# A change to a kernel

A Trainium2 kernel in raw Bass. Each change is traced through the code before it is run; then its result is given, and at the end why.

## The inputs

From the reference program:

~~~python
D_MODEL = 1024
BATCH = 1
SEQ = 256
DEPTH = 2
D_RNN = D_MODEL
N_LRU_BLOCKS = 8
LRU_BLOCK = D_RNN // N_LRU_BLOCKS
CONV_WIDTH = 4
CONV_PAD_LEFT = 1
LRU_C = 8.0
HEAD_DIM = 64
HEADS_PER_GROUP = 4
WINDOWS = (128, 512, 2048)
DILATIONS = (1, 4, 16)
N_GROUPS = len(WINDOWS)
N_ATT_HEADS = N_GROUPS * HEADS_PER_GROUP
ATT_WIDTH = N_ATT_HEADS * HEAD_DIM
ATT_OUT = HEADS_PER_GROUP * HEAD_DIM
ROT_DIM = HEAD_DIM // 4
ROPE_THETA = 500000.0
BAND_BLOCK = 64
N_BRANCHES = 2
IN_WIDTH = 2 * D_RNN + 3 * ATT_WIDTH + N_BRANCHES * D_MODEL
D_FF = 2816
N_EXPERTS = 8
TOP_K = 2
D_EXPERT = 3584
N_DENSE = (DEPTH + 1) // 2
N_MOE = DEPTH // 2
RMS_EPS = 1e-6
kernel_name = "hybrid_rglru_dilated_attn_moe_encoder"
_drawn_inputs = setup_inputs
def setup_inputs(seed: int = 0) -> dict:
    key = jax.random.key(seed)
    ks = jax.random.split(key, 24)
    f32 = jnp.float32
    def nrm(k, shape, fan_in):
        return jax.random.normal(k, shape, f32) * (fan_in ** -0.5)
    u = jax.random.uniform(ks[10], (DEPTH, 2, D_RNN), f32, 0.9, 0.999)
    a0 = u ** (1.0 / LRU_C)
    lru_lambda = jnp.log(a0) - jnp.log1p(-a0)
    return {
        "x": jax.random.normal(ks[0], (BATCH, SEQ, D_MODEL), f32),
        "norm_mix_g": 1.0 + 0.02 * jax.random.normal(ks[1], (DEPTH, D_MODEL), f32),
        "w_in": nrm(ks[2], (DEPTH, D_MODEL, IN_WIDTH), D_MODEL),
        "conv_w": nrm(ks[3], (DEPTH, CONV_WIDTH, D_RNN), CONV_WIDTH),
        "conv_b": 0.02 * jax.random.normal(ks[4], (DEPTH, D_RNN), f32),
        "w_rgate": nrm(ks[5], (DEPTH, 2, N_LRU_BLOCKS, LRU_BLOCK, LRU_BLOCK), LRU_BLOCK),
        "b_rgate": 0.02 * jax.random.normal(ks[6], (DEPTH, 2, D_RNN), f32),
        "w_igate": nrm(ks[7], (DEPTH, 2, N_LRU_BLOCKS, LRU_BLOCK, LRU_BLOCK), LRU_BLOCK),
        "b_igate": 0.02 * jax.random.normal(ks[8], (DEPTH, 2, D_RNN), f32),
        "lru_lambda": lru_lambda,
        "w_proj_lru": nrm(ks[11], (DEPTH, D_RNN, D_MODEL), D_RNN),
        "w_proj_att": nrm(ks[12], (DEPTH, ATT_OUT, D_MODEL), ATT_OUT),
        "w_out": nrm(ks[13], (DEPTH, D_MODEL, D_MODEL), D_MODEL),
        "norm_ffn_g": 1.0 + 0.02 * jax.random.normal(ks[14], (DEPTH, D_MODEL), f32),
        "w_dense_gate": nrm(ks[15], (N_DENSE, D_MODEL, D_FF), D_MODEL),
        "w_dense_up": nrm(ks[16], (N_DENSE, D_MODEL, D_FF), D_MODEL),
        "w_dense_down": nrm(ks[17], (N_DENSE, D_FF, D_MODEL), D_FF),
        "w_router": nrm(ks[18], (N_MOE, D_MODEL, N_EXPERTS), D_MODEL),
        "w_exp_gate": nrm(ks[19], (N_MOE, N_EXPERTS, D_MODEL, D_EXPERT), D_MODEL),
        "w_exp_up": nrm(ks[20], (N_MOE, N_EXPERTS, D_MODEL, D_EXPERT), D_MODEL),
        "w_exp_down": nrm(ks[21], (N_MOE, N_EXPERTS, D_EXPERT, D_MODEL), D_EXPERT),
        "final_norm_g": 1.0 + 0.02 * jax.random.normal(ks[22], (D_MODEL,), f32),
    }
def setup_inputs(seed=0):
    import zlib
    import numpy as np
    out = dict(_drawn_inputs(seed))
    spreads = {}
    factors = {'b_rgate': 3.326, 'b_igate': 2.945, 'final_norm_g': 2.824}
    for name, (base, spread) in spreads.items():
        noise = np.random.default_rng([zlib.crc32(name.encode()), seed]).standard_normal(out[name].shape)
        drawn = base * np.exp(spread * noise) if base else spread * noise
        out[name] = __import__('jax').numpy.asarray(drawn.astype(out[name].dtype))
    for name, factor in factors.items():
        out[name] = (out[name] * factor).astype(out[name].dtype)
    return out
~~~

## The kernel

This version passes the check below. Parts that the changes do not touch are left out, as marked.

~~~python
from contextlib import ExitStack
import numpy as np
import concourse.bass as bass
from concourse import mybir
F32 = mybir.dt.float32
F32R = mybir.dt.float32r
I32 = mybir.dt.int32
ALU = mybir.AluOpType
ACT = mybir.ActivationFunctionType
AX = mybir.AxisListType
P = 128
D = 1024
KT = D // P
T = 256
TB = T // P
DEPTH = 2
CB = 512
HEADS, SLOTS, GROUPS, DH = 12, 4, 3, 64
QK = 2 * HEADS * DH
VW = HEADS * DH
WINDOWS, DILATIONS = (128, 512, 2048), (1, 4, 16)
UNITS = TB * SLOTS
F_DENSE, F_EXP, EXPERTS = 2816, 3584, 8
EPS = 1e-6
SCALE = DH ** -0.5
NEG = -1e30
PART = 2048
HALF = PART // 2
R = 6
H = 4
LAG = 3
SPARE = (LAG + 1) // 2
MIXER = ([(("x", n), "n", i) for i in range(2) for n in range(2)]
# ... lines 34 to 38 left out
DSTEPS = F_DENSE // CB
ESTEPS = F_EXP // CB
E_PARTS = 6 * ESTEPS
NPASS_TOKENS = P
def dense_order():
    out = []
    for c in range(DSTEPS + 1):
        kind, parts = ("n", 2) if c < DSTEPS else ("h", 1)
        step = [((w, c), kind, i) for w in ("gate", "up") for i in range(parts)]
        out += sorted(step, key=lambda part: part[2]) if c == 0 else step
        if c:
            out += [(("down", c - 1, n), "n", 0) for n in range(2)]
    return out[:-1] + [(("down", DSTEPS, 0), "s", 0)] + out[-1:]
def expert_order():
    out = []
    for c in range(ESTEPS):
        out += [("gate", c), ("up", c)]
        if 0 < c < ESTEPS - 2:
            out += [("down", c - 1)]
    return out + [("down", c) for c in range(ESTEPS - 3, ESTEPS)]
def schedule():
    steps = []
    def norm_half(k, n):
        steps.extend([("xg", k, n), ("sq", k, n)])
# ... lines 63 to 65 left out
    for L in range(DEPTH):
        side = {}
        def at(gap, *what):
            side.setdefault(gap, []).extend(what)
# ... lines 70 to 92 left out
        at(16, ("ty", 0))
        at(18, ("ty", 1))
        at(19, ("tq", 0), ("tq", 1))
        at(19.5, ("tq", 2), ("tq", 3))
        at(20, ("tq", 4), ("tq", 5), ("evac", ("g1", 0)))
        for i in range(UNITS + 3):
            stages = [("ap", i - 2), ("as", i), ("av", i - 3), ("aq", i - 2), ("am", i)]
            at(20.5 + i / 2, *(s for s in stages if 0 <= s[1] < UNITS))
        at(21, ("evac", ("g1", 1)), ("lf", 0))
        at(22, ("lf", 1))
        at(23, ("evac", ("g0", 0)), ("lf", 2))
        at(24, ("lf", 3))
        at(25, ("evac", ("g0", 1)))
# ... lines 106 to 151 left out
STEPS = schedule()
def tables():
    half_at, last_half, pair, freed, kinds = {}, {}, {}, {}, {}
    uses, ring = [0, 0, 0], {2: 0, 3: 1}
    todo = []
    for L in range(DEPTH):
# ... lines 158 to 160 left out
    for j, (key, kind, i, width) in enumerate(todo):
# ... lines 162 to 169 left out
                    p = ring[width] % width
                    ring[width] += 1
                pair[key].append(p)
                freed[key].append(uses[p])
                uses[p] += TB
    turn, n = {}, 0
    count = {"tn": 2, "tx": 2, "ty": 2, "tq": 1, "ap": 1, "aq": 1, "av": 1, "ta": 1, "tm": 2, "th": 2}
    for s in STEPS:
        if s[0] in count:
            turn[s] = n
            n += count[s[0]]
    return half_at, last_half, pair, freed, kinds, turn, n, 2 * len(todo)
HALF_AT, LAST_HALF, PAIR, FREED, KIND, TURN, N_TURN, N_HALF = tables()
STATIC_PARTS = N_HALF // 2
TOTAL_PARTS = STATIC_PARTS + EXPERTS * E_PARTS
assert E_PARTS % R == 0 and (2 * E_PARTS) % H == 0
C_ID, C_IOTA, C_BEFORE, C_ONES = 0, P, 2 * P, 3 * P
C_MASK = 4 * P
C_COS = C_MASK + TB * GROUPS * T
C_SIN = C_COS + TB * 8
C_LOW = C_SIN + TB * 8
C_END = C_LOW + EXPERTS * EXPERTS
V_CONVW = 0
V_CONVB = V_CONVW + DEPTH * 4 * KT
V_BR = V_CONVB + DEPTH * KT
V_BI = V_BR + DEPTH * 2 * KT
V_LAM = V_BI + DEPTH * 2 * KT
V_ROUTER = V_LAM + DEPTH * 2 * KT
V_END = V_ROUTER + KT * EXPERTS
E_AT = {key: 4 * i for i, key in enumerate(expert_order())}
E_HALVES = 2 * E_PARTS
AT_COMBINE = [E_AT["up", 0] + 2 + 4 * i for i in range(4)]
AT_SLOT = E_AT["down", 0] + 6
AT_SELECT = AT_SLOT + 2
AT_HID = [E_AT["up", c + 1] for c in range(ESTEPS - 2)] + [E_AT["down", c] for c in
                                                          range(ESTEPS - 3, ESTEPS - 1)]
AT_GATHER = [E_AT["down", ESTEPS - 2] + 2 + j for j in range(2)]
E_USE = {what: n for n, (_, what) in enumerate(sorted(
    [(h, ("combine", i)) for i, h in enumerate(AT_COMBINE)] + [(AT_SLOT, ("slot", 0))]
    + [(h, ("hid", c)) for c, h in enumerate(AT_HID)] + [(h, ("gather", j)) for j, h in enumerate(AT_GATHER)]))}
E_TURNS = len(E_USE)
assert E_TURNS % 2 == 0
def build(nc, stream, gates_w, x_in, norms, consts_in, vecs_in, out):
    with ExitStack() as ctx:
        def keep(name, shape, dt=F32, into=ctx):
            return into.enter_context(nc.sbuf_tensor(name, shape, dt))
        def sem(name):
            return ctx.enter_context(nc.semaphore(name))
# ... lines 218 to 227 left out
        NC = DEPTH * 2 * KT
        rate = keep("rate", [P, 3, NC])
        small = keep("small", [P, 64])
        with ExitStack() as m:
            wg = keep("wg", [P, 2, 2, KT, P], into=m)
        with ExitStack() as m:
            sm = keep("sm", [P, 2, GROUPS * T], into=m)
            pt = [keep("pt0", [P, 2 * GROUPS, P], into=m)]
            att = keep("att", [P, TB, T], into=m)
            with ExitStack() as m2:
                pt.append(keep("pt1", [P, 2 * GROUPS, P], into=m2))
            att_hi = keep("att_hi", [P, 2, T], F32R, m)
            att_lo = keep("att_lo", [P, 2, T], F32R, m)
        keep("wg_place", [P, 4 * KT * P])
        arena = ExitStack()
        with arena:
            qk = keep("qk", [P, TB, QK], into=arena)
# ... lines 245 to 289 left out
        bank = [ctx.enter_context(nc.psum_tensor(f"bank{i}", [P, CB], F32)) for i in range(4)]
        mid = ctx.enter_context(nc.psum_tensor("mid", [P, 2, CB], F32))
        turn = [ctx.enter_context(nc.psum_tensor(f"turn{i}", [P, CB], F32)) for i in range(2)]
        def acc(p, b):
            return mid[:, b, :] if p == 2 else bank[2 * p + b][:, :]
        ident = const[:, C_ID:C_ID + P]
        iota = const[:, C_IOTA:C_IOTA + P]
        before = const[:, C_BEFORE:C_BEFORE + P]
# ... lines 298 to 325 left out
        turned = sem("turned")
        turn_hi = sem("turn_hi")
        turn_free = [sem(f"turn_free{i}") for i in range(2)]
        chain = sem("vector_chain")
# ... lines 330 to 338 left out
        mid_free = sem("mid_free")
# ... lines 340 to 351 left out
        p_ready = sem("probs_ready")
# ... lines 353 to 377 left out
        def product_done(eng, key):
            eng.wait_ge(used, LAST_HALF[key])
        def bank_full(eng, idx):
            eng.wait_ge(turned, idx + 1)
        def bank_read(eng, idx):
            eng.wait_ge(turn_free[idx % 2], idx // 2 + 1)
        def split_hi(act, h, e=0):
            part = h // 2
            if h == 0:
                act.wait_ge(first_landed, 16)
            elif h % 2 == 0 or h == 1:
                act.wait_ge(landed[part % R], 16 * (part // R + 1) + e * (16 * E_PARTS // R))
            if h >= H:
                act.wait_ge(used, h - H + 1 + e * 2 * E_PARTS)
            lo = (h % 2) * HALF
            nc.scalar.activation(w_hi[:, h % H, :], raw[:, part % R, lo:lo + HALF],
                                 ACT.Copy).then_inc(hi_ready, 1)
        def split_lo(dve, h, e=0):
            part = h // 2
            lo = (h % 2) * HALF
            dve.wait_ge(hi_ready, h + 1 + e * 2 * E_PARTS)
            nc.vector.tensor_tensor(w_lo[:, h % H, :], raw[:, part % R, lo:lo + HALF],
                                    w_hi[:, h % H, :].bitcast(F32), ALU.subtract).then_inc(lo_ready, 1)
        def mm3(out_, s_hi, s_lo, wh, wl, start, stop):
            nc.tensor.matmul(out_, s_hi, wh, start=start, stop=False)
            nc.tensor.matmul(out_, s_hi, wl, start=False, stop=False)
            return nc.tensor.matmul(out_, s_lo, wh, start=False, stop=stop)
        def half_of(key, part):
            return HALF_AT[key, part]
        def scans_done(L, d, hf):
            return (L * 2 + d) * KT + 4 * (hf + 1)
        def evac_value(key, n=0):
            return FREED[key][n] + TB
        def evacuated(eng, key, n=0):
            eng.wait_ge(pair_free[PAIR[key][n]], evac_value(key, n))
        def mid_before(L, use):
            lru = min(use, 8)
            at_ = use - lru
            return L * 16 + use, L * (8 * 4 + 8) + 4 * lru + at_
        def xslice(n):
            return slice(n * CB, (n + 1) * CB)
        def x_done(eng, k, n, b):
            L = (k - 1) // 2
            if k == 0:
                eng.wait_ge(s_x[n], 16)
                return
            if k % 2:
                key = (L, ("out", n))
            else:
                key = (L, ("down", DSTEPS, 0) if n == 0 else ("down", DSTEPS - 1, 1))
            eng.wait_ge(pair_free[PAIR[key][0]], FREED[key][0] + b + 1)
# ... lines 429 to 433 left out
            def load(slot_, part):
                sp.dma_start(raw[:, slot_, :], stream[part, :, :]).then_inc(landed[slot_], 16)
            def load_x(n):
                sp.dma_start(x[:, :, xslice(n)], x_in.rearrange("(b p) d -> p b d", p=P)[:, :, xslice(n)]
                             ).then_inc(s_x[n], 16)
            def load_first_gain(n):
                sp.dma_start(gain[:, xslice(n)], norms[0:1, xslice(n)].to_broadcast([P, CB])
                             ).then_inc(s_gain0[n], 16)
# ... lines 442 to 470 left out
        def _(pool):
            def load_gain(k):
                pool.dma_start(gain[:, :], norms[k:k + 1, :].to_broadcast([P, D])).then_inc(s_gain, 16)
            pool.wait_ge(s_x[1], 16)
            pool.dma_start(wg[:, :, :, :, :].rearrange("p a b n d -> p (a b n d)"),
                           gates_w[0, :, :]).then_inc(s_wg, 16)
            for s in STEPS:
# ... lines 478 to 484 left out
                elif s[0] == "la":
                    _, L, d, hf = s
                    n = slice(4 * hf, 4 * hf + 4)
                    pool.wait_ge(mid_free, mid_before(L, d * 4 + 2 * hf + 1)[1] + 4)
                    nc.gpsimd.tensor_tensor(ig[:, n, :], ig[:, n, :], xc[:, n, :],
                                            ALU.mult).then_inc(ix_ready, 1)
                elif s[0] == "rope":
                    L = s[1]
# ... lines 493 to 497 left out
                    NH = QK // DH
# ... lines 499 to 502 left out
                    W = TB * NH * 8
# ... lines 504 to 512 left out
        def _(act):
# ... lines 514 to 516 left out
            def turn_high(dst, src, idx):
                bank_full(act, idx)
                nc.scalar.activation(dst, src, ACT.Copy).then_inc(turn_hi, 1)
                hi[0] += 1
            ahead = [0]
            def split_half():
                split_hi(act, ahead[0])
                ahead[0] += 1
            def square(k, n, b, place, ready=sq_sum):
                if n == 0 and b == 0 and k:
                    act.wait_ge(ms_ready, k)
                nc.scalar.activation(place, x[:, b, xslice(n)], ACT.Square,
                                     accum_out=ss[:, n, b:b + 1]).then_inc(ready, 1)
            def deviation(k):
                act.wait_ge(ms_ready, k + 1)
                nc.scalar.activation(sd, ms, ACT.Sqrt).then_inc(sd_ready, 1)
            for s in STEPS:
# ... lines 534 to 604 left out
                elif kind == "ty":
                    _, L, c = s
                    for k in range(2):
# ... lines 608 to 610 left out
                        nc.scalar.activation(gy[:, n:n + 2, :],
                                             turn[idx % 2][:, :].rearrange("p (n t) -> p n t", n=2),
                                             ACT.Gelu_apprx_tanh).then_inc(turn_free[idx % 2], 1)
                elif kind == "lg":
                    _, L, d, pr = s
                    act.wait_ge(mid_full, mid_before(L, d * 4 + pr)[0] + 1)
                    if L or d:
                        act.wait_ge(scanned, scans_done(L, d - 1, pr // 2))
                    for q in range(2):
                        n = 2 * pr + q
                        for g, (dst, bias) in enumerate(((rg, b_r), (ig, b_i))):
                            nc.scalar.activation(dst[:, n, :], mid[:, q, g * T:(g + 1) * T], ACT.Sigmoid,
                                                 bias=bias[:, L, d, n:n + 1]).then_inc(mid_free, 1)
                elif kind == "la":
                    _, L, d, hf = s
# ... lines 626 to 628 left out
                    else:
                        act.wait_ge(scanned, 4 * k)
                    act.wait_ge(mid_free, mid_before(L, d * 4 + 2 * hf + 1)[1] + 4)
                    for q in range(4):
                        n = 4 * hf + q
# ... lines 634 to 649 left out
                elif kind == "lf":
                    _, L, pr = s
                    act.wait_ge(lru_full, 4 * L + pr + 1)
                    nc.scalar.activation(lru_hi[:, 2 * pr:2 * pr + 2, :], gy[:, 2 * pr:2 * pr + 2, :],
                                         ACT.Copy).then_inc(lru_hi_ready, 1)
                elif kind == "tq" and s[2] % 2 == 0:
# ... lines 656 to 658 left out
                    nc.scalar.activation(qkT[:, s[2], :, :],
                                         turn[idx % 2][:, :].rearrange("p (a t) -> p a t", a=2),
                                         ACT.Copy).then_inc(turn_free[idx % 2], 1)
                elif kind == "am":
                    _, L, u = s
                    k = 8 * L + u
                    act.wait_ge(nm_ready, k + 1)
                    nc.scalar.activation(sm[:, u % 2, :], sm[:, u % 2, :], ACT.Exp,
                                         bias=nm[:, u % 2:u % 2 + 1], scale=SCALE,
                                         accum_out=rs[:, u % 2:u % 2 + 1]).then_inc(p_ready, 1)
                elif kind == "ap":
                    idx = TURN[s]
                    bank_full(act, idx)
                    nc.scalar.activation(pt[s[2] % 2][:, 0:4, :],
                                         turn[idx % 2][:, :].rearrange("p (a t) -> p a t", a=4),
                                         ACT.Copy).then_inc(turn_free[idx % 2], 1)
                elif kind == "ta":
                    turn_high(att_hi[:, :, :],
                              turn[TURN[s] % 2][:, :].rearrange("p (a t) -> p a t", a=2), TURN[s])
                elif kind == "tm":
# ... lines 679 to 698 left out
            def experts(pas):
                t0 = T0 + pas * (2 + EXPERTS * E_TURNS + 4)
                h0 = H0 + pas * EXPERTS * E_HALVES
                def full(idx, e):
                    act.wait_ge(turned, idx + 1 + e * E_TURNS)
                def gather_hi(first, j, e):
                    full(first + j, e)
                    nc.scalar.activation(g_hi[:, 4 * j:4 * j + 4, :],
                                         turn[(first + j) % 2][:, :].rearrange("p (k t) -> p k t", k=4),
                                         ACT.Copy).then_inc(g_hi_ready, 1)
                def output_hi(n, e):
                    act.wait_ge(used, h0 + e * E_HALVES)
                    nc.scalar.activation(y_hi[:, xslice(n)], mid[:, n, :], ACT.Copy).then_inc(y_hi_ready, 1)
                for j in range(2):
                    gather_hi(t0, j, 0)
# ... lines 714 to 747 left out
        def _(pe):
            def turn_bank(idx):
                if idx >= 2:
                    pe.wait_ge(turn_free[idx % 2], idx // 2)
                return turn[idx % 2]
# ... lines 753 to 779 left out
            for s in STEPS:
# ... lines 781 to 825 left out
                elif kind == "lg":
                    _, L, d, pr = s
                    uses, frees = mid_before(L, d * 4 + pr)
                    if frees:
                        pe.wait_ge(mid_free, frees)
                    pe.wait_ge(xc_ready, KT * L + 2 * pr + 2)
                    pe.wait_ge(s_wg, 16 * (L + 1))
                    for q in range(2):
# ... lines 834 to 846 left out
                            ins = nc.tensor.transpose(t_[:, a * T + b * P:a * T + (b + 1) * P],
                                                      qk[:, b, o:o + P], ident)
                    ins.then_inc(turned, 1)
                elif kind == "as":
                    _, L, u = s
                    b, sl = u // SLOTS, u % SLOTS
                    uses, frees = mid_before(L, 8 + u)
                    pe.wait_ge(mid_free, frees)
                    if u == 0:
                        for j in range(4, 6):
                            bank_read(pe, TURN[("tq", L, j)])
                    flat = mid[:, :, :].rearrange("p a c -> p (a c)")
                    for g in range(GROUPS):
                        head = g * SLOTS + sl
                        o = DH * (head % 2)
                        ins = nc.tensor.matmul(flat[:, g * T:(g + 1) * T],
                                               qkT[o:o + DH, head // 2, 0, b * P:(b + 1) * P],
                                               qkT[o:o + DH, head // 2, 1, :], start=True, stop=True)
                    ins.then_inc(mid_full, 1)
                elif kind in ("ap", "aq"):
                    _, L, u = s
                    pe.wait_ge(p_ready, 8 * L + u + 1)
                    t_ = turn_bank(TURN[s])
                    for k, c in enumerate(range(4) if kind == "ap" else range(4, 2 * GROUPS)):
                        ins = nc.tensor.transpose(t_[:, k * P:(k + 1) * P], sm[:, u % 2, c * P:(c + 1) * P],
                                                  ident)
                    ins.then_inc(turned, 1)
                elif kind == "av":
                    _, L, u = s
                    b, sl = u // SLOTS, u % SLOTS
                    for part in ("ap", "aq"):
                        bank_read(pe, TURN[(part, L, u)])
                    idx = TURN[s]
                    t_ = turn_bank(idx)
                    for i in range(2 * GROUPS):
                        g, kb = i // 2, i % 2
                        o = (g * SLOTS + sl) * DH
                        ins = nc.tensor.matmul(t_[:, 0:DH], pt[u % 2][:, i, :], v[:, kb, o:o + DH],
                                               start=i == 0, stop=i == 2 * GROUPS - 1)
                    ins.then_inc(turned, 1)
                elif kind == "ta":
                    _, L = s
                    for u in range(6, 8):
                        bank_read(pe, TURN[("av", L, u)])
                    idx = TURN[s]
# ... lines 892 to 939 left out
            nc.tensor.matmul(bank[0][:, 0:EXPERTS], ones, mask[:, 1, :], start=False,
                             stop=True).then_inc(rank_full, 1)
            def wait_turn(idx, e):
                pe.wait_ge(turn_free[idx % 2], idx // 2 + e * (E_TURNS // 2))
                return turn[idx % 2]
            def read_out(idx, e):
                pe.wait_ge(turn_free[idx % 2], idx // 2 + 1 + e * (E_TURNS // 2))
            def gather(idx, j, e):
                t_ = wait_turn(idx + j, e)
                for k in range(4):
                    kt = 4 * j + k
                    for i, (src, b) in enumerate([(s_, b) for b in range(TB) for s_ in (xn_hi, xn_lo)]):
                        ins = nc.tensor.matmul(t_[:, k * P:(k + 1) * P], src[:, b, kt * P:(kt + 1) * P],
                                               sel[:, b, :], start=i == 0, stop=i == 2 * TB - 1)
                ins.then_inc(turned, 1)
            def combine(idx, i, e):
                b, n = i // 2, i % 2
                t_ = wait_turn(idx, e)
                nc.tensor.matmul(t_[:, :], selT[:, b * P:(b + 1) * P], y_hi[:, xslice(n)],
                                 start=True, stop=False)
                nc.tensor.matmul(t_[:, :], selT[:, b * P:(b + 1) * P], y_lo[:, xslice(n)],
                                 start=False, stop=True).then_inc(turned, 1)
            def experts(pas):
                g0 = pas * (EXPERTS + 1)
# ... lines 964 to 1026 left out
        def _(dve):
            links = [0]
            hi = [0]
            def link(ins):
                ins.then_inc(chain, 1)
                links[0] += 1
                dve.wait_ge(chain, links[0])
            def turn_low(dst, dst_hi, src, idx):
                hi[0] += 1
                dve.wait_ge(turn_hi, hi[0])
                nc.vector.tensor_tensor(dst, src, dst_hi.bitcast(F32),
                                        ALU.subtract).then_inc(turn_free[idx % 2], 1)
            def inverse_deviation(k):
                if k < 2 * DEPTH:
                    dve.wait_ge(sq_sum, 4 * (k + 1))
                link(nc.vector.tensor_tensor(ms, ss[:, 0, :], ss[:, 1, :], ALU.add))
                nc.vector.tensor_scalar(ms, ms, 1.0 / D, EPS, ALU.mult, ALU.add).then_inc(ms_ready, 1)
                dve.wait_ge(sd_ready, k + 1)
                nc.vector.reciprocal(rstd, sd).then_inc(rstd_ready, 1)
                dve.wait_ge(rstd_ready, k + 1)
            def rates(stage):
                r0, r1, r2 = rate[:, 0, :], rate[:, 1, :], rate[:, 2, :]
                TERMS = 9
# ... lines 1050 to 1076 left out
            def split_half():
                split_lo(dve, ahead[0])
                ahead[0] += 1
            last_sum = {}
            for s in STEPS:
# ... lines 1082 to 1172 left out
                elif kind == "tx":
                    _, L, c = s
                    for k in range(2):
                        idx = TURN[s] + k
                        n = 4 * c + 2 * k
                        bank_full(dve, idx)
                        nc.vector.tensor_copy(xT[:, n:n + 2, 1:T + 1],
                                              turn[idx % 2][:, :].rearrange("p (n t) -> p n t", n=2)
                                              ).then_inc(turn_free[idx % 2], 1)
                elif kind == "conv":
                    _, L, pr = s
                    bank_read(dve, TURN[("tx", L, pr // 2)] + pr % 2)
                    for q in range(2):
                        n = 2 * pr + q
# ... lines 1187 to 1234 left out
                elif kind == "lf":
                    _, L, pr = s
                    dve.wait_ge(scanned, scans_done(L, 1, 1))
                    for i in range(2):
                        bank_read(dve, TURN[("ty", L, 1)] + i)
                    y2 = gy[:, 2 * pr:2 * pr + 2, :]
                    nc.vector.tensor_tensor(y2, xT[:, 2 * pr:2 * pr + 2, 0:T], y2,
                                            ALU.mult).then_inc(lru_full, 1)
                    dve.wait_ge(lru_hi_ready, 4 * L + pr + 1)
                    nc.vector.tensor_tensor(lru_lo[:, 2 * pr:2 * pr + 2, :], y2,
                                            lru_hi[:, 2 * pr:2 * pr + 2, :].bitcast(F32),
                                            ALU.subtract).then_inc(lru_ready, 1)
                elif kind == "tq" and s[2] % 2 == 1:
# ... lines 1248 to 1250 left out
                    nc.vector.tensor_copy(qkT[:, s[2], :, :],
                                          turn[idx % 2][:, :].rearrange("p (a t) -> p a t", a=2)
                                          ).then_inc(turn_free[idx % 2], 1)
                elif kind == "am":
                    _, L, u = s
                    b = u // SLOTS
                    uses, frees = mid_before(L, 8 + u)
                    dve.wait_ge(mid_full, uses + 1)
                    if u >= 2:
                        bank_full(dve, TURN[("aq", L, u - 2)])
                    flat = mid[:, :, :].rearrange("p a c -> p (a c)")
                    nc.vector.tensor_tensor_reduce(out=sm[:, u % 2, :], in0=flat[:, 0:GROUPS * T],
                                                   in1=band[:, b, :], scale=1.0, scalar=NEG, op0=ALU.add,
                                                   op1=ALU.max,
                                                   accum_out=mx[:, u % 2:u % 2 + 1]).then_inc(mid_free, 1)
                    dve.wait_ge(mid_free, frees + 1)
                    nc.vector.tensor_scalar(nm[:, u % 2:u % 2 + 1], mx[:, u % 2:u % 2 + 1], -SCALE, None,
                                            ALU.mult).then_inc(nm_ready, 1)
                elif kind == "aq":
                    _, L, u = s
                    idx = TURN[s]
                    bank_full(dve, idx)
                    nc.vector.tensor_copy(pt[u % 2][:, 4:6, :],
                                          turn[idx % 2][:, 0:2 * P].rearrange("p (a t) -> p a t", a=2)
                                          ).then_inc(turn_free[idx % 2], 1)
                    dve.wait_ge(p_ready, 8 * L + u + 1)
                    link(nc.vector.reciprocal(rr[:, u % 2:u % 2 + 1], rs[:, u % 2:u % 2 + 1]))
                elif kind == "av":
                    _, L, u = s
                    b, sl = u // SLOTS, u % SLOTS
                    idx = TURN[s]
                    bank_full(dve, idx)
                    nc.vector.tensor_scalar(att[:, b, sl * DH:(sl + 1) * DH], turn[idx % 2][:, 0:DH],
                                            rr[:, u % 2:u % 2 + 1], None,
                                            ALU.mult).then_inc(turn_free[idx % 2], 1)
                elif kind == "ta":
                    turn_low(att_lo[:, :, :], att_hi[:, :, :],
# ... lines 1288 to 1311 left out
            dve.wait_ge(logit_full, 1)
            nc.vector.tensor_copy(lgT[:, :], mid[0:EXPERTS, 0, 0:T]).then_inc(logit_rows, 1)
            dve.wait_ge(logit_full, 2)
            for b in range(TB):
                nc.vector.tensor_scalar(lg[:, b, :], mid[:, 1, b * EXPERTS:(b + 1) * EXPERTS],
                                        rstd[:, b:b + 1], None, ALU.mult).then_inc(chain, 1)
            links[0] += TB
            dve.wait_ge(chain, links[0])
# ... lines 1320 to 1324 left out
            low = lower.rearrange("p (o a) e -> p o a e", o=1).to_broadcast(shape)
            nc.vector.tensor_tensor(cmp_[:, :, :, :], rival, own, ALU.is_gt).then_inc(chain, 1)
            nc.vector.tensor_tensor(cmp2[:, :, :, :], rival, own, ALU.is_equal).then_inc(chain, 1)
            links[0] += TB + 2
            dve.wait_ge(chain, links[0])
            link(nc.vector.tensor_tensor(cmp2[:, :, :, :], cmp2[:, :, :, :], low, ALU.mult))
            link(nc.vector.tensor_tensor(cmp_[:, :, :, :], cmp_[:, :, :, :], cmp2[:, :, :, :], ALU.add))
            link(nc.vector.tensor_reduce(mask[:, :, :], cmp_[:, :, :, :], AX.X, ALU.add))
            nc.vector.tensor_scalar(mask[:, :, :], mask[:, :, :], 1.5, None, ALU.is_lt).then_inc(mask_ready, 1)
            for b in range(TB):
                ins = nc.vector.tensor_scalar(lg[:, b, :], lg[:, b, :], top[:, b, 0:1], None, ALU.subtract)
# ... lines 1336 to 1348 left out
            def select(col):
                for b in range(TB):
                    nc.vector.tensor_scalar(sel[:, b, :], iota, slot[:, b, col], None,
                                            ALU.is_equal).then_inc(sel_ready, 1)
# ... lines 1353 to 1369 left out
                def gather_lo(first, j, n):
                    dve.wait_ge(g_hi_ready, n)
                    nc.vector.tensor_tensor(g_lo[:, 4 * j:4 * j + 4, :],
                                            turn[(first + j) % 2][:, :].rearrange("p (k t) -> p k t", k=4),
                                            g_hi[:, 4 * j:4 * j + 4, :].bitcast(F32),
                                            ALU.subtract).then_inc(turn_free[(first + j) % 2], 1)
                def output_lo(n, e):
                    dve.wait_ge(y_hi_ready, 2 * g0 + n + 1 + e * 2)
                    nc.vector.tensor_tensor(y_lo[:, xslice(n)], mid[:, n, :], y_hi[:, xslice(n)].bitcast(F32),
                                            ALU.subtract).then_inc(y_ready, 1)
                def add_output(idx, i, e, col):
                    b, n = i // 2, i % 2
                    dve.wait_ge(turned, idx + 1 + e * E_TURNS)
                    xs = x[:, b, xslice(n)]
                    nc.vector.scalar_tensor_tensor(out=xs, in0=turn[idx % 2][:, :], scalar=share[:, b, col],
                                                   in1=xs, op0=ALU.mult,
                                                   op1=ALU.add).then_inc(turn_free[idx % 2], 1)
# ... lines 1387 to 1442 left out
def pack_cols(w, kt, cols):
    return w.reshape(kt, P, cols).transpose(1, 0, 2)
def part_of(w, kind, i):
    if kind == "s":
        return pack_cols(w, 2, D).reshape(P, 2, 2, CB).transpose(0, 2, 1, 3).reshape(P, PART)
    kt = {"n": 4, "h": 8, "w": 2}[kind]
    return pack_cols(w[i * kt * P:(i + 1) * kt * P], kt, w.shape[1]).reshape(P, PART)
def weight_stream(inp):
    out = np.empty((TOTAL_PARTS + SPARE, P, PART), np.float32)
    n = 0
    def put(*part):
        nonlocal n
        out[n] = part_of(*part)
        n += 1
    g0 = 2 * D + 3 * VW
    for L in range(DEPTH):
        w_in = inp["w_in"][L]
        for (what, i), kind, part in MIXER:
            c = i * CB
            if what == "x":
                w = w_in[:, c:c + CB]
            elif what == "y":
                w = w_in[:, D + c:D + c + CB]
            elif what == "qkv":
                w = w_in[:, 2 * D + c:2 * D + min(c + CB, 3 * VW)]
            elif what == "g0":
                w = w_in[:, g0 + c:g0 + c + CB]
            elif what == "g1":
                w = w_in[:, g0 + D + c:g0 + D + c + CB]
            elif what == "lru":
                w = inp["w_proj_lru"][L][:, c:c + CB]
            elif what == "att":
                w = inp["w_proj_att"][L]
            else:
                w = inp["w_out"][L][:, c:c + CB]
            put(w, kind, part)
        if L == 0:
            for name, kind, part in dense_order():
                f = name[1] * CB
                if name[0] == "down":
                    w = inp["w_dense_down"][0][f:f + CB]
                    if kind == "n":
                        w = w[:, name[2] * CB:(name[2] + 1) * CB]
                else:
                    w = inp["w_dense_" + name[0]][0][:, f:f + CB]
                put(w, kind, part)
    for e in range(EXPERTS):
        for what, c in expert_order():
            f = c * CB
            for part in range(2):
                if what == "down":
                    put(inp["w_exp_down"][0, e][f:f + CB], "w", part)
                else:
                    put(inp["w_exp_" + what][0, e][:, f:f + CB], "n", part)
    assert n == TOTAL_PARTS
    out[n:] = out[STATIC_PARTS:STATIC_PARTS + SPARE]
    return out
def constants():
    c = np.zeros((P, C_END), np.float32)
    i = np.arange(P)
    c[:, C_ID:C_ID + P] = np.eye(P)
    c[:, C_IOTA:C_IOTA + P] = i[None, :]
    c[:, C_BEFORE:C_BEFORE + P] = i[:, None] < i[None, :]
    c[:, C_ONES:C_ONES + P] = 1
    k = np.arange(T)
    for b in range(TB):
        rel = (b * P + i)[:, None] - k[None, :]
        for g in range(GROUPS):
            ok = (rel % DILATIONS[g] == 0) & (np.abs(rel) <= WINDOWS[g] // 2)
            o = C_MASK + (b * GROUPS + g) * T
            c[:, o:o + T] = np.where(ok, 0, NEG)
        freq = (np.float32(500000.0) ** (-np.arange(0, 16, 2, dtype=np.float32) / np.float32(16))).astype(np.float32)
        ang = (b * P + i)[:, None].astype(np.float32) * freq[None, :]
        c[:, C_COS + 8 * b:C_COS + 8 * b + 8] = np.cos(ang)
        c[:, C_SIN + 8 * b:C_SIN + 8 * b + 8] = np.sin(ang)
    e = np.arange(EXPERTS)
    c[:, C_LOW:C_END] = (e[None, :] < e[:, None]).astype(np.float32).reshape(1, -1)
    return c
def by_channel(a):
    a = a.reshape(a.shape[:-1] + (a.shape[-1] // P, P))
    return np.moveaxis(a, -1, 0).reshape(P, -1)
def kernel(**inputs):
    import concourse.bacc as bacc
    from concourse.bass_utils import run_bass_kernel_spmd
    inp = {k: np.asarray(a) for k, a in inputs.items()}
# ... lines 1528 to 1530 left out
    gates = np.stack([inp["w_rgate"], inp["w_igate"]], axis=2)
    gates = gates.transpose(0, 4, 1, 2, 3, 5).reshape(DEPTH, P, -1)
    norms = np.stack([inp["norm_mix_g"][0], inp["norm_ffn_g"][0], inp["norm_mix_g"][1],
                      inp["norm_ffn_g"][1], inp["final_norm_g"]])
    arrays = {
        "stream": weight_stream(inp), "gates": np.ascontiguousarray(gates),
        "x": inp["x"].reshape(T, D), "norms": norms, "consts": constants(),
        "vecs": np.ascontiguousarray(vecs),
    }
    nc = bacc.Bacc("TRN2", target_bir_lowering=False, num_devices=1)
    aps = [nc.dram_tensor(f"in_{k}", a.shape, mybir.dt.from_np(a.dtype), kind="ExternalInput").ap()
           for k, a in arrays.items()]
    out = nc.dram_tensor("out_x", (T, D), F32, kind="ExternalOutput").ap()
    build(nc, *aps, out)
    r = run_bass_kernel_spmd(nc, [{f"in_{k}": a for k, a in arrays.items()}], core_ids=[0])
    return r.results[0]["out_x"].reshape(1, T, D)
~~~

## The check

Each version is built for the chip and then run in the instruction-level simulator with its race detector on. The run must end, and the outputs must be finite and agree with the reference within bounds. A version can fail by a data race, a semaphore race, a deadlock, NaN or inf, wrong values, a read of memory that it has not written, or a refusal by the build. The simulator fills memory that was never written with NaN and refuses most reads of bytes that still belong to an earlier tile. The race detector takes semaphore waits and drains, with what follows from them, as order. Queue order serves between TensorE's matmuls and transposes, except in the row-tile case below; on another engine it does not order a compute instruction's write after an earlier compute instruction's read, whatever the distance. It also counts as data races, when nothing orders them, two engines on one PSUM bank and 32-partition quadrant, reads included; two matmuls from different row tiles of one tiling mode into one bank and quadrant; and two Pool instructions in which different Q7 cores both read or both write the same 16 partitions, the cores being counted from each operand's start partition. A wait on an engine's compute instruction covers its earlier compute instructions. Most reads of SBUF or PSUM bytes last written under another tensor's name are refused, padding included.

## Change 1, to the kernel above

~~~diff
--- before.py
+++ after.py
@@ -20,6 +20,8 @@
 VW = HEADS * DH
 WINDOWS, DILATIONS = (128, 512, 2048), (1, 4, 16)
 UNITS = TB * SLOTS
+KEYS = T + 2 * P
+RES = 4
 F_DENSE, F_EXP, EXPERTS = 2816, 3584, 8
 EPS = 1e-6
 SCALE = DH ** -0.5
@@ -96,7 +98,7 @@
         at(19.5, ("tq", 2), ("tq", 3))
         at(20, ("tq", 4), ("tq", 5), ("evac", ("g1", 0)))
         for i in range(UNITS + 3):
-            stages = [("ap", i - 2), ("as", i), ("av", i - 3), ("aq", i - 2), ("am", i)]
+            stages = [("ap", i - 2), ("as", i), ("av", i - 3), ("am", i)]
             at(20.5 + i / 2, *(s for s in stages if 0 <= s[1] < UNITS))
         at(21, ("evac", ("g1", 1)), ("lf", 0))
         at(22, ("lf", 1))
@@ -173,7 +175,7 @@
                 freed[key].append(uses[p])
                 uses[p] += TB
     turn, n = {}, 0
-    count = {"tn": 2, "tx": 2, "ty": 2, "tq": 1, "ap": 1, "aq": 1, "av": 1, "ta": 1, "tm": 2, "th": 2}
+    count = {"tn": 2, "tx": 2, "ty": 2, "tq": 1, "ap": 1, "av": 1, "ta": 1, "tm": 2, "th": 2}
     for s in STEPS:
         if s[0] in count:
             turn[s] = n
@@ -185,7 +187,7 @@
 assert E_PARTS % R == 0 and (2 * E_PARTS) % H == 0
 C_ID, C_IOTA, C_BEFORE, C_ONES = 0, P, 2 * P, 3 * P
 C_MASK = 4 * P
-C_COS = C_MASK + TB * GROUPS * T
+C_COS = C_MASK + TB * KEYS
 C_SIN = C_COS + TB * 8
 C_LOW = C_SIN + TB * 8
 C_END = C_LOW + EXPERTS * EXPERTS
@@ -231,11 +233,9 @@
         with ExitStack() as m:
             wg = keep("wg", [P, 2, 2, KT, P], into=m)
         with ExitStack() as m:
-            sm = keep("sm", [P, 2, GROUPS * T], into=m)
-            pt = [keep("pt0", [P, 2 * GROUPS, P], into=m)]
+            sm = keep("sm", [P, 2, KEYS], into=m)
+            pt = [keep(f"pt{i}", [P, KEYS // P, P], into=m) for i in range(2)]
             att = keep("att", [P, TB, T], into=m)
-            with ExitStack() as m2:
-                pt.append(keep("pt1", [P, 2 * GROUPS, P], into=m2))
             att_hi = keep("att_hi", [P, 2, T], F32R, m)
             att_lo = keep("att_lo", [P, 2, T], F32R, m)
         keep("wg_place", [P, 4 * KT * P])
@@ -414,6 +414,10 @@
             lru = min(use, 8)
             at_ = use - lru
             return L * 16 + use, L * (8 * 4 + 8) + 4 * lru + at_
+        def att_free(L, u):
+            return mid_before(L, 8)[1] if u < 2 else mid_before(L, 8 + u - 1)[1]
+        def by_residue(a):
+            return a.rearrange("p n (j r) -> p n r j", r=RES)
         def xslice(n):
             return slice(n * CB, (n + 1) * CB)
         def x_done(eng, k, n, b):
@@ -669,7 +673,7 @@
                 elif kind == "ap":
                     idx = TURN[s]
                     bank_full(act, idx)
-                    nc.scalar.activation(pt[s[2] % 2][:, 0:4, :],
+                    nc.scalar.activation(pt[s[2] % 2][:, :, :],
                                          turn[idx % 2][:, :].rearrange("p (a t) -> p a t", a=4),
                                          ACT.Copy).then_inc(turn_free[idx % 2], 1)
                 elif kind == "ta":
@@ -850,39 +854,36 @@
                 elif kind == "as":
                     _, L, u = s
                     b, sl = u // SLOTS, u % SLOTS
-                    uses, frees = mid_before(L, 8 + u)
-                    pe.wait_ge(mid_free, frees)
+                    pe.wait_ge(mid_free, att_free(L, u))
                     if u == 0:
                         for j in range(4, 6):
                             bank_read(pe, TURN[("tq", L, j)])
-                    flat = mid[:, :, :].rearrange("p a c -> p (a c)")
-                    for g in range(GROUPS):
+                    own = slice(b * P, (b + 1) * P)
+                    for g, keys, o_ in ((0, slice(0, T), 0), (1, own, T), (2, own, T + P)):
                         head = g * SLOTS + sl
                         o = DH * (head % 2)
-                        ins = nc.tensor.matmul(flat[:, g * T:(g + 1) * T],
-                                               qkT[o:o + DH, head // 2, 0, b * P:(b + 1) * P],
-                                               qkT[o:o + DH, head // 2, 1, :], start=True, stop=True)
+                        ins = nc.tensor.matmul(mid[:, u % 2, o_:o_ + keys.stop - keys.start],
+                                               qkT[o:o + DH, head // 2, 0, own],
+                                               qkT[o:o + DH, head // 2, 1, keys], start=True, stop=True)
                     ins.then_inc(mid_full, 1)
-                elif kind in ("ap", "aq"):
+                elif kind == "ap":
                     _, L, u = s
                     pe.wait_ge(p_ready, 8 * L + u + 1)
                     t_ = turn_bank(TURN[s])
-                    for k, c in enumerate(range(4) if kind == "ap" else range(4, 2 * GROUPS)):
-                        ins = nc.tensor.transpose(t_[:, k * P:(k + 1) * P], sm[:, u % 2, c * P:(c + 1) * P],
+                    for c in range(KEYS // P):
+                        ins = nc.tensor.transpose(t_[:, c * P:(c + 1) * P], sm[:, u % 2, c * P:(c + 1) * P],
                                                   ident)
                     ins.then_inc(turned, 1)
                 elif kind == "av":
                     _, L, u = s
                     b, sl = u // SLOTS, u % SLOTS
-                    for part in ("ap", "aq"):
-                        bank_read(pe, TURN[(part, L, u)])
+                    bank_read(pe, TURN[("ap", L, u)])
                     idx = TURN[s]
                     t_ = turn_bank(idx)
-                    for i in range(2 * GROUPS):
-                        g, kb = i // 2, i % 2
+                    for i, (g, kb) in enumerate(((0, 0), (0, 1), (1, b), (2, b))):
                         o = (g * SLOTS + sl) * DH
                         ins = nc.tensor.matmul(t_[:, 0:DH], pt[u % 2][:, i, :], v[:, kb, o:o + DH],
-                                               start=i == 0, stop=i == 2 * GROUPS - 1)
+                                               start=i == 0, stop=i == KEYS // P - 1)
                     ins.then_inc(turned, 1)
                 elif kind == "ta":
                     _, L = s
@@ -1176,8 +1177,8 @@
                         idx = TURN[s] + k
                         n = 4 * c + 2 * k
                         bank_full(dve, idx)
-                        nc.vector.tensor_copy(xT[:, n:n + 2, 1:T + 1],
-                                              turn[idx % 2][:, :].rearrange("p (n t) -> p n t", n=2)
+                        nc.vector.tensor_copy(by_residue(xT[:, n:n + 2, 1:T + 1]),
+                                              turn[idx % 2][:, :].rearrange("p (n r j) -> p n r j", n=2, r=RES)
                                               ).then_inc(turn_free[idx % 2], 1)
                 elif kind == "conv":
                     _, L, pr = s
@@ -1238,7 +1239,8 @@
                     for i in range(2):
                         bank_read(dve, TURN[("ty", L, 1)] + i)
                     y2 = gy[:, 2 * pr:2 * pr + 2, :]
-                    nc.vector.tensor_tensor(y2, xT[:, 2 * pr:2 * pr + 2, 0:T], y2,
+                    y4 = y2.rearrange("p n (r j) -> p n r j", r=RES)
+                    nc.vector.tensor_tensor(y4, by_residue(xT[:, 2 * pr:2 * pr + 2, 0:T]), y4,
                                             ALU.mult).then_inc(lru_full, 1)
                     dve.wait_ge(lru_hi_ready, 4 * L + pr + 1)
                     nc.vector.tensor_tensor(lru_lo[:, 2 * pr:2 * pr + 2, :], y2,
@@ -1257,22 +1259,18 @@
                     uses, frees = mid_before(L, 8 + u)
                     dve.wait_ge(mid_full, uses + 1)
                     if u >= 2:
-                        bank_full(dve, TURN[("aq", L, u - 2)])
-                    flat = mid[:, :, :].rearrange("p a c -> p (a c)")
-                    nc.vector.tensor_tensor_reduce(out=sm[:, u % 2, :], in0=flat[:, 0:GROUPS * T],
+                        bank_full(dve, TURN[("ap", L, u - 2)])
+                    nc.vector.tensor_tensor_reduce(out=sm[:, u % 2, :], in0=mid[:, u % 2, :],
                                                    in1=band[:, b, :], scale=1.0, scalar=NEG, op0=ALU.add,
                                                    op1=ALU.max,
                                                    accum_out=mx[:, u % 2:u % 2 + 1]).then_inc(mid_free, 1)
                     dve.wait_ge(mid_free, frees + 1)
                     nc.vector.tensor_scalar(nm[:, u % 2:u % 2 + 1], mx[:, u % 2:u % 2 + 1], -SCALE, None,
                                             ALU.mult).then_inc(nm_ready, 1)
-                elif kind == "aq":
+                elif kind == "ap":
                     _, L, u = s
-                    idx = TURN[s]
-                    bank_full(dve, idx)
-                    nc.vector.tensor_copy(pt[u % 2][:, 4:6, :],
-                                          turn[idx % 2][:, 0:2 * P].rearrange("p (a t) -> p a t", a=2)
-                                          ).then_inc(turn_free[idx % 2], 1)
+                    if u >= 2:
+                        bank_read(dve, TURN[("av", L, u - 2)])
                     dve.wait_ge(p_ready, 8 * L + u + 1)
                     link(nc.vector.reciprocal(rr[:, u % 2:u % 2 + 1], rs[:, u % 2:u % 2 + 1]))
                 elif kind == "av":
@@ -1497,6 +1495,8 @@
     assert n == TOTAL_PARTS
     out[n:] = out[STATIC_PARTS:STATIC_PARTS + SPARE]
     return out
+def token_order():
+    return np.arange(T).reshape(T // RES, RES).transpose().reshape(T)
 def constants():
     c = np.zeros((P, C_END), np.float32)
     i = np.arange(P)
@@ -1504,15 +1504,17 @@
     c[:, C_IOTA:C_IOTA + P] = i[None, :]
     c[:, C_BEFORE:C_BEFORE + P] = i[:, None] < i[None, :]
     c[:, C_ONES:C_ONES + P] = 1
-    k = np.arange(T)
+    token = token_order()
     for b in range(TB):
-        rel = (b * P + i)[:, None] - k[None, :]
-        for g in range(GROUPS):
+        o = C_MASK + b * KEYS
+        here = token[b * P:(b + 1) * P]
+        for g, keys in ((0, token), (1, here), (2, here)):
+            rel = here[:, None] - keys[None, :]
             ok = (rel % DILATIONS[g] == 0) & (np.abs(rel) <= WINDOWS[g] // 2)
-            o = C_MASK + (b * GROUPS + g) * T
-            c[:, o:o + T] = np.where(ok, 0, NEG)
+            c[:, o:o + len(keys)] = np.where(ok, 0, NEG)
+            o += len(keys)
         freq = (np.float32(500000.0) ** (-np.arange(0, 16, 2, dtype=np.float32) / np.float32(16))).astype(np.float32)
-        ang = (b * P + i)[:, None].astype(np.float32) * freq[None, :]
+        ang = here[:, None].astype(np.float32) * freq[None, :]
         c[:, C_COS + 8 * b:C_COS + 8 * b + 8] = np.cos(ang)
         c[:, C_SIN + 8 * b:C_SIN + 8 * b + 8] = np.sin(ang)
     e = np.arange(EXPERTS)
@@ -1534,7 +1536,7 @@
                       inp["norm_ffn_g"][1], inp["final_norm_g"]])
     arrays = {
         "stream": weight_stream(inp), "gates": np.ascontiguousarray(gates),
-        "x": inp["x"].reshape(T, D), "norms": norms, "consts": constants(),
+        "x": np.ascontiguousarray(inp["x"].reshape(T, D)[token_order()]), "norms": norms, "consts": constants(),
         "vecs": np.ascontiguousarray(vecs),
     }
     nc = bacc.Bacc("TRN2", target_bir_lowering=False, num_devices=1)
@@ -1543,4 +1545,4 @@
     out = nc.dram_tensor("out_x", (T, D), F32, kind="ExternalOutput").ap()
     build(nc, *aps, out)
     r = run_bass_kernel_spmd(nc, [{f"in_{k}": a for k, a in arrays.items()}], core_ids=[0])
-    return r.results[0]["out_x"].reshape(1, T, D)
+    return r.results[0]["out_x"].reshape(RES, T // RES, D).transpose(1, 0, 2).reshape(1, T, D)
~~~

### Trace

1. The diff, hunk by hunk.
 - Constants: `KEYS = 512`, `RES = 4`.
 - Schedule and `count`: the "aq" step goes, with its turn slot.
 - `C_COS`: mask columns 1536 become 1024.
 - Allocation: `sm` [P,2,512], `pt` two of [P,4,128], `pt1` no longer nested.
 - Helpers: `att_free`, `by_residue`.
 - ACT "ap": writes all of `pt[u%2]`.
 - PE "as": writes bank `mid[:, u % 2]`. "ap" makes four transposes, "av" four matmuls.
 - DVE: "tx" and "lf" reorder columns; "am" reads one bank; the reciprocal moves from "aq" to "ap" behind a `bank_read`.
 - Host: `token_order`, masks, rope angles, `x` in, result out.

2. Token permutation. `arange(256).reshape(64,4).transpose()` puts token 4j+r at position 64r+j. Block 0 holds residues 0 and 1, block 1 holds 2 and 3. Groups 1 and 2 need rel % 4 == 0 and rel % 16 == 0, so their keys share the query's residue and hence its block. Does leaving out the other block lose an allowed key? No: every dropped entry carried NEG, whose exponential is 0. Group 0 keeps all 256 keys. The output reshape (4,64,D) transposed sends row 64r+j back to 4j+r, the inverse. Rope uses `here`, the true token numbers.

3. Conv and scan need natural order. "tx": `turn` viewed as `p (n r j)` has column 64r+j; the target `p n (j r) -> p n r j` has column 1+4j+r. Position 64r+j is token 4j+r, so xT is natural. "lf" reads `xT[..., 0:T]` through the same view into `y4`, whose column 64r+j is permuted like gy. `lru_hi` and `lru_lo` then read gy flat, all permuted. Are the operands legal? Each has three free dims (2, 4, 64). The ISA layout is four-dimensional for the copy; the Trainium skill's scalar-operands page gives `s3s3d3_tt` three 3-D patterns, and the existing `cmp_` compares already have three free dims. Starts stay on 4 bytes. The in-place `y4` has identical input and output patterns.

4. Score bank. Unit u writes columns 0:256, 256:384 and 384:512 of `mid[:, u%2]`, 512 fp32, exactly one 2 KiB bank. Three `start=True` matmuls share it; does a later one hurt the earlier? The Trainium skill's PSUM page says `first_mm` clears bits and not data, and each of the three is a complete group, so the values stay. Row tile: o = 64·(head%2), and head%2 = sl%2 = u%2 for every g. One bank therefore sees only one row tile during attention; odd and even units use different banks.

5. `mid_free`. Layer 0: as(0) and as(1) wait 32, the last LRU release. as(2) waits `mid_before(0,9)[1]` = 33, which is am(0), the former user of bank 0. as(7) waits 38, which is am(5), bank 1. Layer 1 adds 40. So while DVE reads bank u%2, PE may write only the other bank. am(u) waits mid_full ≥ 16L+8+u+1; PE running one ahead only exceeds it. DVE's self-wait is 32+u+1, with DVE alone incrementing once the 32 are in. The total stays 40, so a later lg at L=1 still waits 40.

6. Turn numbering, relative. ap0=0, ap1=1, av0=2, ap2=3, av1=4, ..., ap7=13, av6=14, av7=15. Sixteen slots instead of 24 keep parity per layer. PE ap(2), slot 3, waits for slot 1's release, ap1 read by ACT. av(1), slot 4, waits for slot 2, av0 read by DVE. av7, slot 15, waits for slot 13, ACT's ap7. Each bank's increments are serialized by that PE wait, so ACT and DVE increments cannot swap.

7. `sm` reuse. am(u) overwrites `sm[u%2]` after `bank_full(ap, u-2)`. That increment is on the last of four transposes, so every read of unit u-2 is past; ACT's exponential came earlier through `p_ready`.

8. `pt` reuse. ACT ap(u) overwrites `pt[u%2]` while av(u-2) might read it? PE issues av(u-2) in trip i=u+1 and ap(u) in trip u+2. The PSUM page says MATMULs complete in program order, and the wait on ap(u)'s `turned` covers the earlier one. av(u) waits `bank_read(ap,u)`, ACT's write of all four chunks.

9. The moved reciprocal. Old order in a trip was av(i-3) before the reciprocal for i-2; now it is the reverse. It writes `rr[u%2]`, last read by av(u-2). For u=2 (trip 4): av(0) was issued in trip 3, and `bank_read(av,0)` waits for its completion. For u=7 it waits av(5), issued in trip 8. For u=0 and 1 in layer 1, the intervening `link` waits on DVE completions cover layer 0's av. The next av reads `rr` after `link` has waited. `rs`: reciprocal(u-2) in trip u precedes am(u) on DVE, and ACT's next write to that column waits `nm_ready` u+1. `nm`: DVE has waited `p_ready` for u-2 at ap(u-2), before rewriting that column in am(u).

10. Deadlock by trip i. PE goes ap(i-2), as(i), av(i-3); ACT ap(i-2), am(i); DVE ap(i-2), av(i-3), am(i). DVE ap waits on ACT am(i-2) and its own av(i-4), both from earlier trips. as(i) waits am(i-2). am(i) on DVE waits ap(i-2) and as(i), PE's first steps. At trip 2, ap0 needs p_ready of unit 0 from trip 0. Trips 9 and 10 drain ap7, av6, av7. No wait points forward.

11. Memory under `wg`. The new tensors take 1024+512+512+512+512+512 = 3584 floats against 4096, inside the place. `sm` is first written after mid_full of as(0), behind every lg matmul that read wg; `pt` and `att` follow later PE steps. Each is written wholly before its reads: four chunks of pt, eight 64-column pieces of att. The layer-1 wg load's wait is partly left out; the diff adds no consumer past "ta" and its product.

12. PV mapping. Chunks 0..3 are (g0,kb0), (g0,kb1), (g1,b), (g2,b), the same order as the score columns and masks: mask offsets 0, 256, 384 per block. `band`'s definition is left out; am needs it 512 wide per block, the width `C_COS - C_MASK` now gives for two blocks. ta still waits av6 and av7, covering all of att.

13. Weighing. Router ranks depend on token order, but the expert set and sums do not. The riskiest new access is the early write of `rr`, closed by `bank_read(dve, TURN[("av", L, u - 2)])`; next is PE running a unit ahead in `mid`, closed by `att_free`. No fault was found; the residual doubt is in the unseen `band` line. The forecast is a pass.

Verdict before the run: it passes the check (chance of passing: 88 in 100).

### Result

The version passed the check. It also gave the right result on a Trainium2 chip.

## Why change 1 passed

A near version failed with a data race:

~~~text
RaceCondition: Single-core race (core 0)
WRITE(small) without proper synchronization with prior op READ(small) which is DVE instruction #211, but this WRITE is only synchronized with DVE instructions through #210.
Prior Instruction I-9048 : DVE TensorScalarPtr wait:S[turned]>=31 out=[dt.float32@att_set+320:[[512, 128], [1, 64]]] in=[dt.float32@turn0_set:[[512, 128], [1, 64]], dt.float32@small_set+15:[[64, 128], [1, 1]]] op0=AluOpType.mult reverse0=False op1=AluOpType.bypass reverse1=False apply_transpose=False is_tensor_scalar_addr=False is_scalar_tensor_tensor=False is_tensor_tensor_scan=False negate_second_output=False  update:S[turn_free0]++1
[cut]
~~~

From that version to this one:

~~~diff
--- before.py
+++ after.py
@@ -1270,4 +1270,6 @@
                 elif kind == "ap":
                     _, L, u = s
+                    if u >= 2:
+                        bank_read(dve, TURN[("av", L, u - 2)])
                     dve.wait_ge(p_ready, 8 * L + u + 1)
                     link(nc.vector.reciprocal(rr[:, u % 2:u % 2 + 1], rs[:, u % 2:u % 2 + 1]))
~~~

The riskiest access is the reciprocal's write of `rr[:, u % 2:u % 2 + 1]`, moved from "aq" to "ap". `bank_read(dve, TURN[("av", L, u - 2)])` keeps it behind "av" of unit u-2, which reads that column.

The near version lacks only those two added lines. Its message names the read: `att_set+320` is 256 + 64, so b=1, sl=1, unit 5. `turned>=31` makes the index 30, hence `turn_free0`. The write is likely the reciprocal of unit 7. In trip 9 it follows unit 5's "av" of trip 8. Its wait `p_ready` for unit 7 descends from "am" of unit 7, issued in trip 7, before that read. For units 2 to 6 an "am" after the read waits on its own `mid_free` increment, which covers it; trip 8 has no "am". The added wait requires `turn_free[0]` at 16, the increment of that very "av".

In the earlier kernel the reciprocal followed `bank_full` of "aq". PE's slots there ran "av" of unit 5 at 18, "ap" of 7 at 20, "aq" of 7 at 22, each `turn_bank` waiting for the slot two before, so that read was already covered.

The rule comes from the check and the message: queue order on DVE does not order a write after an earlier read.

The trace in hindsight. The forecast was right. Step 9 decided it: it follows the reciprocal from "aq" to "ap", sets its write of `rr[u%2]` against the read in av(u-2), and closes it with `bank_read`, including u=7 against av(5) of trip 8, the pair the near version's message points to. It does not say that units 2 to 6 are also covered by an intervening "am".

The recount gives sixteen turn slots, 38 for as(7), and 3584 of 4096 floats.

Steps 11, 12 and 13 rested partly on left-out lines: the layer-1 gate load, the `band` definition and the expert ranking. The pass settles these for the tested inputs.

To carry over. When a same-engine write to a two-column scratch buffer is moved earlier and the step whose waits covered it is removed, check the last units separately, since a neighbouring step that happened to give the order may no longer be issued there.
